# A change to a kernel

A Trainium2 kernel in Tile. Each change is traced through the code before it is run; then its result is given, and at the end why.

## The inputs

From the reference program:

~~~python
D_MODEL = 2048
BATCH = 1
SEQ = 512
DEPTH = 1
S5_GROUP = 16
S5_W = 3 * D_MODEL // 8
S5_GROUPS = S5_W // S5_GROUP
S5_STATE = 64
S5_CHUNK = 128
S5_DT_MIN = 0.001
S5_DT_MAX = 0.1
RWKV_HEAD = 64
RWKV_W = 5 * D_MODEL // 16
RWKV_HEADS = RWKV_W // RWKV_HEAD
RWKV_DECAY_LORA = 96
RWKV_AAA_LORA = 128
RWKV_MV_LORA = 64
RWKV_GATE_LORA = 256
RWKV_COLS = 3 * RWKV_W + RWKV_DECAY_LORA + RWKV_AAA_LORA + RWKV_GATE_LORA
RWKV_LNX_EPS = 64e-5
GLA_DV = 128
GLA_DK = 64
GLA_V = 5 * D_MODEL // 16
GLA_HEADS = GLA_V // GLA_DV
GLA_K = GLA_HEADS * GLA_DK
GLA_LORA = 16
GLA_TAU = 16.0
GLA_CHUNK = 64
GLA_COLS = 2 * GLA_K + 2 * GLA_V + GLA_LORA
N_BRANCH = 3
GATE_COLS = N_BRANCH * D_MODEL
IN_COLS = S5_W + RWKV_COLS + GLA_COLS + GATE_COLS
MIX_W = S5_W + RWKV_W + GLA_V
D_FF = 4 * D_MODEL
NORM_EPS = 1e-6
kernel_name = "hybrid_s5_rwkv7_gla_gated_trunk"
_first_inputs = setup_inputs
_narrow_inputs = setup_inputs
~~~

The reference program's inputs, by name, type and shape:

~~~text
x: float32 [1, 512, 2048]
norm_mix: float32 [1, 2048]
w_in: float32 [1, 2048, 11248]
gate_bias: float32 [1, 6144]
s5_lambda_re: float32 [1, 48, 64]
s5_lambda_im: float32 [1, 48, 64]
s5_log_step: float32 [1, 48]
s5_b_re: float32 [1, 48, 64, 16]
s5_b_im: float32 [1, 48, 64, 16]
s5_c_re: float32 [1, 48, 16, 64]
s5_c_im: float32 [1, 48, 16, 64]
s5_d: float32 [1, 768]
s5_glu_w: float32 [1, 768, 768]
s5_glu_b: float32 [1, 768]
rwkv_mu: float32 [1, 2400]
rwkv_w_lora: float32 [1, 96, 640]
rwkv_w0: float32 [1, 640]
rwkv_a_lora: float32 [1, 128, 640]
rwkv_a0: float32 [1, 640]
rwkv_g_lora: float32 [1, 256, 640]
rwkv_k_k: float32 [1, 640]
rwkv_k_a: float32 [1, 640]
rwkv_r_k: float32 [1, 640]
rwkv_lnx_w: float32 [1, 640]
rwkv_lnx_b: float32 [1, 640]
rwkv_vres_a: float32 [0, 2048, 64]
rwkv_vres_mu: float32 [0, 64]
rwkv_vres_b: float32 [0, 64, 640]
rwkv_vres_bias: float32 [0, 640]
gla_alpha_lora: float32 [1, 16, 320]
gla_alpha_bias: float32 [1, 320]
gla_norm_g: float32 [1, 640]
w_up: float32 [1, 2048, 2048]
w_out: float32 [1, 2048, 2048]
norm_mlp: float32 [1, 2048]
mlp_w1: float32 [1, 2048, 8192]
mlp_w2: float32 [1, 8192, 2048]
final_norm: float32 [2048]
~~~

## The kernel

This version passes the check below. Parts that the changes do not touch are left out, as marked.

~~~python
import math
import numpy as np
import concourse.bass as bass
import concourse.tile as tile
from concourse import mybir
F32 = mybir.dt.float32
F32R = mybir.dt.float32r
I32 = mybir.dt.int32
AF = mybir.ActivationFunctionType
ALU = mybir.AluOpType
PSUM = bass.MemoryType.PSUM
P = 128
T = 512
class K:
    def __init__(self, tc):
        self.tc = tc
        self.nc = tc.nc
    def ps(self, name):
        return self.psp.tile([P, 512], F32, name=name, tag="mx", bufs=self.psb)
    def mul(self, out, a, b, eng=None):
        (eng or self.nc.vector).tensor_tensor(out, a, b, ALU.mult)
    def add(self, out, a, b, eng=None):
        (eng or self.nc.vector).tensor_tensor(out, a, b, ALU.add)
    def sub(self, out, a, b, eng=None):
        (eng or self.nc.vector).tensor_tensor(out, a, b, ALU.subtract)
    def ts(self, out, a, s1, op0, s2=None, op1=None, eng=None):
        e = eng or self.nc.vector
        if op1 is None:
            e.tensor_scalar(out, a, s1, None, op0)
        else:
            e.tensor_scalar(out, a, s1, s2, op0, op1)
    def stt(self, out, a, s, b, op0, op1):
        self.nc.vector.scalar_tensor_tensor(out, a, s, b, op0, op1)
    def cmul(self, o_re, o_im, a_re, a_im, b_re, b_im, t1, t2, eng=None):
        self.mul(t1, a_re, b_re, eng)
        self.mul(t2, a_im, b_im, eng)
        self.mul(o_im, a_re, b_im, eng)
        self.sub(o_re, t1, t2, eng)
        self.mul(t1, a_im, b_re, eng)
        self.add(o_im, o_im, t1, eng)
    def s5_params(self, d_par, pool, keep):
        nc = self.nc
        NG = 48
        par = pool.tile([P, 3, NG], F32, name="s5par")
# ... lines 45 to 47 left out
        def new(dt=F32):
            n[0] += 1
            return pool.tile([P, NG], dt, name=f"s5s{n[0]}")
# ... lines 51 to 55 left out
        BIG = 12582912.0
# ... lines 57 to 83 left out
        NA = 2
        am = pool.tile([P, NA, NG], F32, name="s5am")
        nc.vector.tensor_copy(am[:, 0], a)
        self.ts(am[:, 1], a, 8.0, ALU.mult)
        y = pool.tile([P, NA, NG], F32, name="s5ey")
        em2 = pool.tile([P, NA, NG], F32, name="s5em")
# ... lines 90 to 99 left out
        r, r8 = new(), keep.tile([P, NG], F32, name="s5r8")
        self.ts(r, em, 1.0, ALU.add)
        self.ts(r8, em2[:, 1], 1.0, ALU.add)
        NT = 7
        def big(nm):
            return pool.tile([P, NT, NG], F32, name="s5b" + nm)
        TH = big("th")
# ... lines 107 to 140 left out
        pk = keep.tile([P, 2, NT - 1, NG], F32, name="s5ph")
# ... lines 142 to 155 left out
        cr, ci = keep.tile([P, NG], F32, name="s5cr"), keep.tile([P, NG], F32, name="s5ci")
# ... lines 157 to 164 left out
        LR = keep.tile([P, NG, 9], F32, name="s5LR")
        LI = keep.tile([P, NG, 9], F32, name="s5LI")
# ... lines 167 to 170 left out
        w1 = pool.tile([P, NG, 4], F32, name="s5w1")
        w2 = pool.tile([P, NG, 4], F32, name="s5w2")
# ... lines 173 to 178 left out
    def s5_batch(self, bt, zd, d_mat, pool, out):
        nc = self.nc
        S = self.s5
        gs = slice(4 * bt, 4 * bt + 4)
        LR, LI = S["LR"], S["LI"]
        G = nc.gpsimd
        def tl(nm, shape, bufs=2):
            return pool.tile(shape, F32, name=f"{nm}{bt}", tag=nm, bufs=bufs)
# ... lines 187 to 215 left out
        CO, SI = tl("s5CO", [P, 4, 64]), tl("s5SI", [P, 4, 64])
        G.memset(CO[:, :, 0:1], 1.0)
        G.memset(SI[:, :, 0:1], 0.0)
        tb1, tb2 = tl("s5tb1", [P, 4, 32]), tl("s5tb2", [P, 4, 32])
        for k in range(6):
# ... lines 221 to 224 left out
            self.cmul(CO[:, :, m:2 * m], SI[:, :, m:2 * m], CO[:, :, 0:m], SI[:, :, 0:m], br, bi,
                      tb1[:, :, 0:m], tb2[:, :, 0:m], G)
        U = tl("s5U", [P, 4, 64])
        f0 = 64 * (bt % 2)
        zv = zd[f0:f0 + 64].rearrange("(g i) (s c) -> i g s c", i=16, s=8)
        for k in range(8):
            nc.sync.dma_start(U[16 * k:16 * k + 16], zv[:, :, 7 - k, :])
        TT = tl("s5T", [P, 4, P])
        G.memset(TT, 0.0)
        yield 18
        ET = []
        for nm, E in (("s5ET1", E1), ("s5ET2", E2)):
# ... lines 237 to 243 left out
        pt = self.ps(f"s5kkp{bt}")
# ... lines 245 to 251 left out
        yield 2
        flat = lambda t: t.rearrange("p g c -> p (g c)")
        v4 = lambda p: p[:, 0:256].rearrange("p (g c) -> p g c", g=4)
        pe = [self.ps(f"s5e{bt}{q}") for q in range(2)]
# ... lines 256 to 267 left out
        self.mul(x1[:, :, 1:64], CO[:, :, 0:63], st[:, :, 0:63])
        self.stt(x2[:, :, 1:64], st[:, :, 0:63], -1.0, SI[:, :, 0:63], ALU.mult, ALU.mult)
        yield 7
        py = self.ps(f"s5y{bt}")
        for g in range(4):
            o = py[:, g * 64:(g + 1) * 64]
# ... lines 274 to 278 left out
        yd = self.dr.tile([64, T], F32, name=f"s5yd{bt}")
# ... lines 280 to 283 left out
    def s5_out(self, d_glu, zd, yd, pool, store):
        nc = self.nc
        CG = 2 * math.sqrt(2 / math.pi)
        def tl(nm, j, bufs=1):
            return pool.tile([P, T], F32, name=f"{nm}{j}", tag=nm, bufs=bufs)
        ge, hl = [], []
        for j in range(6):
            y, z, t = tl(f"s5o{j}", ""), tl("s5oz", j, 2), tl("s5ot", j, 2)
            for q in range(2):
                nc.sync.dma_start(y[64 * q:64 * q + 64], yd[2 * j + q])
            nc.sync.dma_start(z, zd[j])
            self.stt(y, z, self.col("s5_d", j), y, ALU.mult, ALU.add)
            nc.scalar.activation(t, y, AF.Square)
            self.ts(t, t, 0.044715, ALU.mult, 1.0, ALU.add)
            self.mul(t, t, y)
            nc.scalar.activation(t, t, AF.Sigmoid, scale=CG)
            self.mul(y, y, t)
            hi = pool.tile([P, T], F32R, name=f"s5h{j}")
            lo = pool.tile([P, T], F32R, name=f"s5l{j}")
            self.hl(y, hi, lo)
            ge.append(y)
            hl.append((hi, lo))
            yield 6
        yield -1
        for j in range(6):
            pt = self.gps(f"glu{j}")
            yield from self.gemm(f"glu{j}", d_glu[j], [(pt, 6)], hl)
            t, o = tl("s5ot", f"b{j}", 2), tl("s5oz", f"b{j}", 2)
            nc.scalar.activation(t, pt, AF.Sigmoid, bias=self.col("glu_b", j))
            vc = lambda a: a.rearrange("p (t c) -> p c t", t=8)
            self.mul(o.rearrange("p (c t) -> p c t", t=8), vc(ge[j]), vc(t))
            store(j, o)
    def shift(self, z, mu, omm, name, pool, out=None):
        nc = self.nc
        sh = pool.tile([P, T + 1], F32, name="sh" + name, tag="sh", bufs=2)
        nc.gpsimd.memset(sh[:, 0:1], 0.0)
        nc.scalar.activation(sh[:, 1:T + 1], z, AF.Copy, scale=mu)
        if out is None:
            out = pool.tile([P, T], F32, name="zs" + name, tag="zs", bufs=4)
        self.stt(out, z, omm, sh[:, 0:T], ALU.mult, ALU.add)
        return out
    def rsq(self, v, y, t):
        nc = self.nc
        nc.scalar.activation(t, v, AF.Ln)
        nc.scalar.activation(y, t, AF.Exp, scale=-0.5)
        self.mul(t, y, y)
        self.mul(t, t, v)
        self.ts(t, t, -0.5, ALU.mult, 1.5, ALU.add)
        self.mul(y, y, t)
    def rwkv_prep(self, i, r, k, vp, tw, ta, pool, hold, dn, done):
        nc = self.nc
        v = vp[:, 64:64 + T]
        C = math.exp(-0.5)
        def tl(nm, shape=(P, T), bufs=1):
            return pool.tile(list(shape), F32, name=f"{nm}{i}", tag=nm, bufs=bufs)
# ... lines 339 to 341 left out
        nc.scalar.activation(sgm, pw, AF.Sigmoid, bias=self.col("w0", i))
# ... lines 343 to 345 left out
        nc.scalar.activation(a, pa, AF.Sigmoid, bias=self.col("a0", i))
# ... lines 347 to 354 left out
        sq = tl("rsq")
        nc.scalar.activation(sq, k, AF.Square, scale=self.col("k_k", i))
        yield 3
        pk = self.ps(f"pk{i}")
        nc.tensor.matmul(pk, self.bones, sq, start=True, stop=True)
# ... lines 360 to 365 left out
        BK = tl("rBK", (P, 8, P))
        AR = hold.tile([P, 8, P], F32, name=f"rAR{i}", tag="rAR", bufs=1)
# ... lines 368 to 380 left out
        bon = hold.tile([P, T], F32, name=f"bon{i}", tag="bon", bufs=1)
        self.mul(bon, pb, v)
        eL = hold.tile([P, 8], F32, name=f"eL{i}", tag="reL", bufs=1)
        nc.vector.tensor_copy(eL, v8(E1)[:, :, 63])
        BKT = hold.tile([P, 8, P], F32, name=f"BKT{i}", tag="rBKT", bufs=1)
        SAV = hold.tile([P, 8, P], F32, name=f"SAV{i}", tag="rSAV", bufs=1)
# ... lines 387 to 396 left out
        SC = hold.tile([P, 16, P], F32, name=f"rSC{i}", tag="rSC", bufs=1)
# ... lines 398 to 408 left out
        done(dict(AR=AR, bon=bon, eL=eL, BKT=BKT, SAV=SAV, SC=SC))
    def rwkv_inverse(self, dn, dx, pool, n=80):
        nc = self.nc
        N = pool.tile([n, 64, 64], F32, name="rN")
        tmp = pool.tile([n, 1024], F32, name="rNt")
        nc.sync.dma_start(N, dn)
        for j in range(62, 0, -1):
            w = 63 - j
            t = tmp[:, 0:j * w].rearrange("u (a b) -> u a b", a=j)
            self.mul(t, N[:, 0:j, j:j + 1].broadcast_to([n, j, w]), N[:, j:j + 1, j + 1:64].broadcast_to([n, j, w]))
            self.add(N[:, 0:j, j + 1:64], N[:, 0:j, j + 1:64], t)
            yield 1
        nc.vector.memset(N.rearrange("u s t -> u (s t)")[:, 0::65], 1.0)
        nc.sync.dma_start(dx, N)
    def rwkv_chain(self, i, q, dx, tg, pool, store):
        nc = self.nc
        def tl(nm, shape=(P, T), bufs=1):
            return pool.tile(list(shape), F32, name=f"{nm}{i}", tag=nm, bufs=bufs)
        AR, SC, BKT, SAV, eL = q["AR"], q["SC"], q["BKT"], q["SAV"], q["eL"]
        XT = tl("rXT", (64, 16, 64), 2)
        nc.sync.dma_start(XT, dx[16 * i:16 * i + 16].rearrange("u s t -> s u t"))
        S = tl("rS", (P, 8, P), 2)
        nc.gpsimd.memset(S, 0.0)
        for c in range(8):
            pr = self.ps(f"prh{i}{c}")
            if c:
                nc.tensor.matmul(pr[0:64, 0:P], AR[:, c, 0:64], S[:, c, :], start=True, stop=False)
            for h in range(2):
                nc.tensor.matmul(pr[0:64, 64 * h:64 * h + 64], SC[64:128, 8 * h + c, 0:64], SAV[64:128, c, 64 * h:64 * h + 64],
                                 start=not c, stop=(not c) or h == 1)
            rh = tl("rrh", (64, P), 4)
            nc.vector.tensor_copy(rh, pr[0:64, 0:P])
            yield 2
            pu = self.ps(f"pu{i}{c}")
            for h in range(2):
                nc.tensor.matmul(pu[0:64, 64 * h:64 * h + 64], XT[:, 8 * h + c, :], rh[:, 64 * h:64 * h + 64],
                                 start=True, stop=True)
            nc.vector.tensor_copy(SAV[0:64, c, :], pu[0:64, 0:P])
            yield 2
            if c < 7:
                pn = self.ps(f"pn{i}{c}")
                nc.tensor.matmul(pn[:, 0:P], BKT[:, c, :], SAV[:, c, :], start=True, stop=True)
                for h in range(2):
                    hs = slice(64 * h, 64 * h + 64)
                    self.ts(S[hs, c + 1, hs], S[hs, c, hs], eL[hs, c:c + 1], ALU.mult)
                    self.stt(S[hs, c + 1, hs], pn[hs, hs], eL[hs, c:c + 1], S[hs, c + 1, hs], ALU.mult, ALU.add)
                yield 2
        py = self.ps(f"py{i}")
        for c in range(8):
            o = py[:, 64 * c:64 * c + 64]
            nc.tensor.matmul(o, S[:, c, :], AR[:, c, 64:128], start=True, stop=False)
            for h in range(2):
                nc.tensor.matmul(o[64 * h:64 * h + 64], SAV[:, c, 64 * h:64 * h + 64], SC[:, 8 * h + c, 64:128],
                                 start=False, stop=True)
        y = tl("ry", bufs=2)
        nc.scalar.copy(y, py)
        yield 2
        pm = self.ps(f"pm{i}")
        nc.tensor.matmul(pm, self.bones64, y, start=True, stop=True)
        self.sub(y, y, pm)
        sq = tl("rq1")
        nc.scalar.activation(sq, y, AF.Square)
        yield 8
        pv = self.ps(f"pvr{i}")
        nc.tensor.matmul(pv, self.bones64, sq, start=True, stop=True)
        var, rs = tl("rq2"), tl("rq3")
# ... lines 475 to 480 left out
        pg = self.ps(f"pg{i}")
        for kt in range(2):
            nc.tensor.matmul(pg, self.g_lora[:, kt, i * P:(i + 1) * P], tg[kt], start=kt == 0, stop=kt == 1)
        self.mul(y, y, pg)
        store(6 + i, y)
    LEVELS = (64, 32, 16, 8, 4, 2, 1)
    def gla_pair(self, i, q, k, za, vs, sil, outs, pool):
# ... lines 488 to 490 left out
        def tl(nm, shape=(P, T), bufs=1):
            return pool.tile(list(shape), F32, name=f"{nm}{i}", tag=nm, bufs=bufs)
# ... lines 493 to 500 left out
        nc.scalar.activation(t1, t1, AF.Ln, bias=1.0)
# ... lines 502 to 505 left out
        AT = [tl(f"glA{h}", (P, 4, P)) for h in range(heads)]
# ... lines 507 to 514 left out
        def level(m):
            nb = T // (2 * m)
            D, X = tl("glD", bufs=2)[0:n], tl("glX", bufs=3)[0:n]
            bv, Dv, Xv, kv, qv = (a.rearrange("p (a e t) -> p a e t", a=nb, e=2) for a in (b, D, X, k, q))
            ref = bv[:, :, 0, m - 1:m].broadcast_to([n, nb, m])
            self.sub(Dv[:, :, 0], ref, bv[:, :, 0])
            self.sub(Dv[:, :, 1], bv[:, :, 1], ref)
            nc.scalar.activation(D, D, AF.Exp, scale=1 / 16.)
            self.mul(Xv[:, :, 0], Dv[:, :, 0], kv[:, :, 0])
            self.mul(Xv[:, :, 1], Dv[:, :, 1], qv[:, :, 1])
            return X
        X = [level(self.LEVELS[0]), level(self.LEVELS[1])]
# ... lines 527 to 533 left out
        yield 12
        KT = tl("glKT", (P, 3, P))
        pt = self.ps(f"glkt{i}")
# ... lines 537 to 539 left out
        for l in range(len(self.LEVELS)):
# ... lines 541 to 549 left out
            if l == 0:
# ... lines 551 to 555 left out
                S = tl("glS", (P, 3, P))[0:n]
# ... lines 557 to 559 left out
            yield 3
# ... lines 561 to 585 left out
    def gla_vtok(self, h, v, pool):
        nc = self.nc
        pt = self.ps(f"glvt{h}")
        for c in range(4):
            nc.tensor.transpose(pt[:, c * P:c * P + P], v[:, c * P:c * P + P], self.ident)
        vt = pool.tile([P, 4, P], F32, name=f"glv{h}", tag="glv", bufs=2)
        nc.scalar.copy(vt, pt.rearrange("p (c q) -> p c q", c=4))
        return vt
    def gla_all(self, zdr, zad, d, pool, store):
        nc = self.nc
        Z = 25
        def ld(src, nm, bufs=2):
            t = pool.tile([P, T], F32, name=f"{nm}_{self.uid()}", tag=nm, bufs=bufs)
            nc.sync.dma_start(t, src)
            return t
        self.g_alpha = pool.tile([P, 320], F32, name="g_alpha")
        nc.sync.dma_start(self.g_alpha, d["g_alpha"])
        self.mask_g = pool.tile([P, 7, P], I32, name="mask_g")
        nc.sync.dma_start(self.mask_g, d["mask_g"])
        za = ld(zad, "za", 1)
        for i in range(3):
# ... lines 607 to 610 left out
            else:
                q, k = ld(zdr[Z + 4], "gzq"), pool.tile([P, T], F32, name="gk4", tag="gzk", bufs=2)
# ... lines 613 to 625 left out
D = 2048
NT = 16
LEVELS = K.LEVELS
class Trunk(K):
    GP = "g"
    def wtiles(self, name, src, n):
        nc = self.nc
        with self.tc.high_priority(self.wprio):
            raw = self.wp.tile([P, n * P], F32, name=f"wr{name}", tag="wraw", bufs=self.wraw)
            nc.sync.dma_start(raw, src)
            hi = self.wp.tile([P, n * P], F32R, name=f"wh{name}", tag="whi", bufs=self.whl)
            lo = self.wp.tile([P, n * P], F32R, name=f"wl{name}", tag="wlo", bufs=self.whl)
            nc.scalar.copy(hi, raw)
            self.sub(lo, raw, hi)
        return hi, lo
    def gemm(self, name, src, parts, rhs):
        nc = self.nc
        seq = []
        for ps, n in parts:
            seq += [(ps, k == 0, k == n - 1) for k in range(n)]
        for h0 in range(0, len(seq), 8):
            n = min(8, len(seq) - h0)
            hi, lo = self.wtiles(f"{name}_{h0}", src[:, h0 * P:(h0 + n) * P], n)
            for q in range(n):
                ps, first, last = seq[h0 + q]
                xh, xl = rhs[h0 + q]
                ws = slice(q * P, q * P + P)
                nc.tensor.matmul(ps, hi[:, ws], xh, start=first, stop=False)
                nc.tensor.matmul(ps, hi[:, ws], xl, start=False, stop=False)
                nc.tensor.matmul(ps, lo[:, ws], xh, start=False, stop=last)
                if q % 2:
                    yield 1
    def run(self, g):
        for _ in g:
            self.pump()
    def pump(self):
        if self.mixer is None:
            return
        if self.wait > 1:
            self.wait -= 1
            return
        self.wait = next(self.mixer, 0)
        if not self.wait:
            self.mixer = None
    def together(self, gens, width):
        gens = iter(gens)
        live = []
        while True:
            while len(live) < width:
                g = next(gens, None)
                if g is None:
                    break
                live.append([g, 0])
            if not live:
                return
            for e in list(live):
                e[1] -= 1
                if e[1] <= 0:
                    n = next(e[0], 0)
                    if n:
                        e[1] = n
                    else:
                        live.remove(e)
            yield 1
    def after(self, g, n):
        yield n
        yield from g
    def gps(self, name):
        return self.psp.tile([P, T], F32, name=name, tag="g", bufs=self.gb)
    def hl(self, x, hi, lo, eng=None):
        self.nc.scalar.copy(hi, x)
        self.sub(lo, x, hi, eng)
    def rnorm(self, acc, R, t):
        nc = self.nc
        pm = self.ps(f"pn_{self.uid()}")
        nc.tensor.matmul(pm, self.onesD, acc, start=True, stop=True)
        self.ts(acc, pm, 1e-6, ALU.add)
        self.rsq(acc, R, t)
    def uid(self):
        self._u = getattr(self, "_u", 0) + 1
        return self._u
    def main(self, d, out):
        nc, tc = self.nc, self.tc
        self.wprio = 100000
        self.wraw, self.whl = 3, 3
        self.gb, self.psb = 2, 6
        self.mixer, self.wait = None, 0
        with tc.tile_pool(name="const", bufs=1) as cp, \
                tc.tile_pool(name="s5par", bufs=1) as s5p, \
                tc.tile_pool(name="wts", bufs=1) as wp, \
                tc.tile_pool(name="acts", bufs=32) as ap, \
                tc.tile_pool(name="stage", bufs=3) as stg, \
                tc.tile_pool(name="psum", bufs=1, space=PSUM) as psp, \
                tc.tile_pool(name="dram", bufs=1, space=bass.MemoryType.DRAM) as dr:
            self.wp, self.psp, self.ap, self.stg, self.dr = wp, psp, ap, stg, dr
            def mixpool(name):
                return tc.tile_pool(name=name, bufs=1, reuse_waits="tile")
            pcol = cp.tile([P, NCOL], F32, name="pcol")
            nc.sync.dma_start(pcol, d["pcol"])
            cst = cp.tile([P, NCST], F32, name="cst")
# ... lines 726 to 730 left out
            omm = cp.tile([P, NMU], F32, name="omm")
            self.ts(omm, pcol[:, 0:NMU], -1.0, ALU.mult, 1.0, ALU.add)
            def col(n, i=0):
                if n.startswith("omm"):
                    j = COLS["mu" + n[3:]] + i
                    return omm[:, j:j + 1]
                j = COLS[n] + i
                return pcol[:, j:j + 1]
            self.col = col
            with tc.manual_schedule(engines={mybir.EngineType.PE}):
                R = cp.tile([P, T], F32, name="R")
                u = []
                with mixpool("xin") as xp:
                    acc = xp.tile([P, T], F32, name="acc")
                    for kt in range(NT):
                        xt = xp.tile([P, T], F32, name=f"x{kt}", tag="x", bufs=4)
                        nc.sync.dma_start(xt, d["xT"][kt])
                        xg = xp.tile([P, T], F32, name=f"xg{kt}", tag="xg", bufs=3)
                        self.ts(xg, xt, col("norm_mix", kt), ALU.mult)
                        hi = ap.tile([P, T], F32R, name=f"uh{kt}", tag="act")
                        lo = ap.tile([P, T], F32R, name=f"ul{kt}", tag="act")
                        self.hl(xg, hi, lo)
                        u.append((hi, lo))
                        sq = xp.tile([P, T], F32, name=f"sq{kt}", tag="sq", bufs=3)
# ... lines 755 to 759 left out
                    t = xp.tile([P, T], F32, name="rt")
                    self.rnorm(acc, R, t)
                def zgemm(j):
                    pt = self.gps(f"z{j}")
                    self.run(self.gemm(f"in{j}", d["w_in"][j], [(pt, NT)], u))
                    z = stg.tile([P, T], F32, name=f"zs{j}", tag="z")
                    if 19 <= j < 25:
                        cs = lambda a: a.rearrange("p (c s) -> p c s", s=8)
                        self.mul(z.rearrange("p (s c) -> p c s", s=8), cs(pt), cs(R))
                    else:
                        self.mul(z, pt, R)
                    return z
                def zspill(j):
                    z = zgemm(j)
                    t = dr.tile([P, T], F32, name=f"zd{j}")
                    nc.sync.dma_start(t, z)
                    return t
                zdr = {}
                dn = dr.tile([80, 64, 64], F32, name="dn")
                dx = dr.tile([80, 64, 64], F32, name="dx")
# ... lines 780 to 782 left out
                def ystore(j, t):
                    y = dr.tile([P, T], F32, name=f"y{j}")
                    nc.sync.dma_start(y, t)
                    yd[j] = y
                def prep_done(i):
                    def f(q):
                        sp = {}
                        for nm in ("AR", "BKT", "SAV", "SC", "bon", "eL"):
                            shape = list(q[nm].shape)
                            if nm == "SAV":
                                dt = dr.tile([64] + shape[1:], F32, name=f"d{nm}{i}")
                                nc.sync.dma_start(dt, q[nm][64:128])
                            else:
                                dt = dr.tile(shape, F32, name=f"d{nm}{i}")
                                nc.sync.dma_start(dt, q[nm])
                            sp[nm] = dt
                        spill[i] = sp
                    return f
                def chain(i, tg, rp):
                    q = {}
                    for nm in ("AR", "BKT", "SAV", "SC", "bon", "eL"):
                        shape = list(spill[i][nm].shape)
                        if nm == "SAV":
                            q[nm] = rp.tile([P] + shape[1:], F32, name=f"{nm}l{i}", tag="l" + nm, bufs=2)
                            nc.sync.dma_start(q[nm][64:128], spill[i][nm])
                        else:
                            q[nm] = rp.tile(shape, F32, name=f"{nm}l{i}", tag="l" + nm, bufs=2)
                            nc.sync.dma_start(q[nm], spill[i][nm])
                    yield 4
                    yield from self.rwkv_chain(i, q, dx, tg, rp, ystore)
                def mixers():
                    with mixpool("rinv") as ip:
                        with mixpool("s5a") as sp:
                            self.s5_params(d["s5par"], sp, s5p)
                        with mixpool("s5b") as sp:
                            while 24 not in zdr:
                                yield 1
                            yield from self.together(
                                [self.rwkv_inverse(dn, dx, ip),
                                 self.together([self.s5_batch(b, zdr[19 + b // 2], d["s5mat"], sp, s5y) for b in range(12)], 2)], 2)
                    while 39 not in zdr:
                        yield 1
                    with mixpool("gla") as gp:
                        yield from self.gla_all(zdr, zad, d, gp, ystore)
                    with mixpool("rchain") as rp:
                        tg = []
                        for q in range(2):
                            t = rp.tile([P, T], F32, name=f"tg{q}")
                            nc.sync.dma_start(t, tgd[q])
                            tg.append(t)
                        self.g_lora = rp.tile([P, 2, 640], F32, name="g_lora")
                        nc.sync.dma_start(self.g_lora, d["g_lora"])
                        yield from self.together([chain(i, tg, rp) for i in range(5)], 2)
                with mixpool("rprep") as rp:
                    self.w_lora = rp.tile([P, 640], F32, name="w_lora")
                    self.a_lora = rp.tile([P, 640], F32, name="a_lora")
# ... lines 839 to 841 left out
                    zad = dr.tile([P, T], F32, name="zad")
                    nc.sync.dma_start(zad, z)
                    lw = self.shift(z, col("mu_l"), col("omm_l"), "lw", rp)
                    tw = rp.tile([P, T], F32, name="tw")
                    nc.scalar.activation(tw, lw, AF.Tanh)
                    ta = rp.tile([P, T], F32, name="ta")
# ... lines 848 to 850 left out
                    for q in range(2):
# ... lines 852 to 854 left out
                        t = dr.tile([P, T], F32, name=f"tgd{q}")
                        nc.sync.dma_start(t, lg)
                        tgd.append(t)
                    for i in range(5):
                        rk = []
                        vp = rp.tile([P, 64 + T], F32, name=f"vp{i}", tag="vp", bufs=2)
# ... lines 861 to 865 left out
                        while self.mixer is not None:
                            self.pump()
                        self.mixer, self.wait = self.after(self.rwkv_prep(i, rk[0], rk[1], vp, tw, ta, rp, rp, dn, prep_done(i)), 3), 0
                    zdr[19] = zspill(19)
                    zdr[20] = zspill(20)
# ... lines 871 to 877 left out
                for j in range(48):
                    if j == 40:
                        while self.mixer is not None:
                            self.pump()
                        s5cp = mixpool("s5c")
                        s5o = self.s5_out(d["glu"], [zdr[19 + q] for q in range(6)], s5y, s5cp.__enter__(), ystore)
                        self.mixer, self.wait = iter(lambda: next(s5o), -1), 0
                    if j == 45:
                        while self.mixer is not None:
# ... lines 887 to 891 left out
                    z = stg.tile([P, T], F32, name=f"gz{j}", tag="z")
                    self.mul(z, pt, R)
                    nc.scalar.activation(z, z, AF.Sigmoid, bias=col("gate_b", j))
                    gd[j] = dr.tile([P, T], F32, name=f"gd{j}")
                    nc.sync.dma_start(gd[j], z)
                m = []
                with mixpool("merge") as mp:
                    yy = []
                    for j in range(NT):
                        t = mp.tile([P, T], F32, name=f"yl{j}", tag="yl", bufs=2)
                        nc.sync.dma_start(t, yd[j])
                        hi = mp.tile([P, T], F32R, name=f"yh{j}")
                        lo = mp.tile([P, T], F32R, name=f"yo{j}")
                        self.hl(t, hi, lo)
                        yy.append((hi, lo))
                    for j in range(NT):
                        gt = []
                        for q in range(3):
                            t = mp.tile([P, T], F32, name=f"gl{j}_{q}", tag=f"gl{q}", bufs=2)
# ... lines 911 to 918 left out
                        hi = ap.tile([P, T], F32R, name=f"mh{j}", tag="act")
                        lo = ap.tile([P, T], F32R, name=f"ml{j}", tag="act")
                        self.hl(gt[0], hi, lo)
                        m.append((hi, lo))
                with mixpool("mlp") as mp:
                    x1 = [mp.tile([P, T], F32, name=f"x1_{j}") for j in range(NT)]
                    hh = []
                    acc = mp.tile([P, T], F32, name="acc1")
                    tmp = mp.tile([P, T], F32, name="rt1")
                    for j in range(NT):
# ... lines 929 to 932 left out
                        hg = stg.tile([P, T], F32, name=f"hg{j}", tag="z")
                        self.ts(hg, x1[j], col("norm_mlp", j), ALU.mult)
                        if j < 11:
                            hi = mp.tile([P, T], F32R, name=f"hh{j}")
                            lo = mp.tile([P, T], F32R, name=f"ho{j}")
                        else:
                            hi = ap.tile([P, T], F32R, name=f"hh{j}", tag="act")
                            lo = ap.tile([P, T], F32R, name=f"ho{j}", tag="act")
# ... lines 941 to 944 left out
                        else:
                            sq = stg.tile([P, T], F32, name=f"sq1_{j}", tag="z")
# ... lines 947 to 949 left out
                    acc2 = mp.tile([P, T], F32, name="acc2")
                    for c in range(8):
                        aa = []
                        for q in range(8):
# ... lines 954 to 956 left out
                            t = stg.tile([P, T], F32, name=f"a{f}", tag="z")
# ... lines 958 to 960 left out
                            hi = ap.tile([P, T], F32R, name=f"ah{f}", tag="act")
                            lo = ap.tile([P, T], F32R, name=f"al{f}", tag="act")
                            self.hl(t, hi, lo)
                            aa.append((hi, lo))
                        for j in range(NT):
# ... lines 966 to 968 left out
                            if c == 7:
                                if j == 0:
                                    nc.scalar.activation(acc2, x1[j], AF.Square)
                                else:
                                    sq = stg.tile([P, T], F32, name=f"sq2_{j}", tag="z")
# ... lines 974 to 980 left out
_RW = ("w0", "a0", "k_k", "k_a", "r_k", "lnx_w", "lnx_b")
COLS, NCOL = {}, 0
# ... lines 983 to 986 left out
NMU = 19
CST, NCST = {}, 0
# ... lines 989 to 992 left out
def constants():
# ... lines 994 to 1005 left out
    return cst, mg
def slabs(w, kt):
    n = w.shape[1] // 128
    return np.ascontiguousarray(w.reshape(kt, 128, n, 128).transpose(2, 1, 0, 3)).reshape(n, 128, kt * 128)
def pack(i):
# ... lines 1011 to 1015 left out
    rw, gl, ga = 768, 768 + 2400, 768 + 2400 + 1936
# ... lines 1017 to 1039 left out
    r["g_lora"] = np.ascontiguousarray(i["rwkv_g_lora"][0].reshape(2, 128, 640).transpose(1, 0, 2))
# ... lines 1041 to 1051 left out
def kernel(**inputs):
# ... lines 1053 to 1057 left out
    d = {n[3:]: nc.dram_tensor(n, a.shape, mybir.dt.from_np(a.dtype), kind="ExternalInput").ap() for n, a in arrays.items()}
    out = nc.dram_tensor("out_0", (16, 128, 512), F32, kind="ExternalOutput").ap()
    with tile.TileContext(nc) as tc:
# ... lines 1061 to 1065 left out
~~~

## The check

Each version is built for the chip and then run in the instruction-level simulator with its race detector on. The run must end, and the outputs must be finite and agree with the reference within bounds. A version can fail by a data race, a semaphore race, a deadlock, NaN or inf, wrong values, a read of memory that it has not written, or a refusal by the build. The simulator fills memory that was never written with NaN and refuses most reads of bytes that still belong to an earlier tile. Tile gives a tile its slot at its first write; tiles of one tag take their slots in the order in which the code first writes them, while other ready work may be reordered; a deadlock over slots is found when the kernel is built. The race detector takes semaphore waits and drains, with what follows from them, as order. Queue order serves between TensorE's matmuls and transposes, except in the row-tile case below; on another engine it does not order a compute instruction's write after an earlier compute instruction's read, whatever the distance. It also counts as data races, when nothing orders them, two engines on one PSUM bank and 32-partition quadrant, reads included; two matmuls from different row tiles of one tiling mode into one bank and quadrant; and two Pool instructions in which different Q7 cores both read or both write the same 16 partitions, the cores being counted from each operand's start partition. A wait on an engine's compute instruction covers its earlier compute instructions. Most reads of SBUF or PSUM bytes last written under another tensor's name are refused, padding included.

## Change 1, to the kernel above

~~~diff
--- before.py
+++ after.py
@@ -176,7 +176,7 @@
             self.cmul(LR[:, :, m + 1:2 * m + 1], LI[:, :, m + 1:2 * m + 1],
                       LR[:, :, 1:m + 1], LI[:, :, 1:m + 1], br, bi, w1[:, :, :m], w2[:, :, :m])
         self.s5 = dict(LR=LR, LI=LI, ph=ph, r8=r8, cr=cr, ci=ci)
-    def s5_batch(self, bt, zd, d_mat, pool, out):
+    def s5_batch(self, bt, zdr, d_mat, pool, out):
         nc = self.nc
         S = self.s5
         gs = slice(4 * bt, 4 * bt + 4)
@@ -223,10 +223,12 @@
             br = pc[:, gs].unsqueeze(2).broadcast_to([P, 4, m])
             bi = psn[:, gs].unsqueeze(2).broadcast_to([P, 4, m])
             self.cmul(CO[:, :, m:2 * m], SI[:, :, m:2 * m], CO[:, :, 0:m], SI[:, :, 0:m], br, bi,
-                      tb1[:, :, 0:m], tb2[:, :, 0:m], G)
+                      tb1[:, :, 0:m], tb2[:, :, 0:m], G if k < 5 else nc.vector)
         U = tl("s5U", [P, 4, 64])
         f0 = 64 * (bt % 2)
-        zv = zd[f0:f0 + 64].rearrange("(g i) (s c) -> i g s c", i=16, s=8)
+        while 19 + bt // 2 not in zdr:
+            yield 1
+        zv = zdr[19 + bt // 2][f0:f0 + 64].rearrange("(g i) (s c) -> i g s c", i=16, s=8)
         for k in range(8):
             nc.sync.dma_start(U[16 * k:16 * k + 16], zv[:, :, 7 - k, :])
         TT = tl("s5T", [P, 4, P])
@@ -415,9 +417,10 @@
         for j in range(62, 0, -1):
             w = 63 - j
             t = tmp[:, 0:j * w].rearrange("u (a b) -> u a b", a=j)
-            self.mul(t, N[:, 0:j, j:j + 1].broadcast_to([n, j, w]), N[:, j:j + 1, j + 1:64].broadcast_to([n, j, w]))
-            self.add(N[:, 0:j, j + 1:64], N[:, 0:j, j + 1:64], t)
-            yield 1
+            with self.tc.high_priority(-self.low):
+                self.mul(t, N[:, 0:j, j:j + 1].broadcast_to([n, j, w]), N[:, j:j + 1, j + 1:64].broadcast_to([n, j, w]))
+                self.add(N[:, 0:j, j + 1:64], N[:, 0:j, j + 1:64], t)
+            yield 2
         nc.vector.memset(N.rearrange("u s t -> u (s t)")[:, 0::65], 1.0)
         nc.sync.dma_start(dx, N)
     def rwkv_chain(self, i, q, dx, tg, pool, store):
@@ -425,42 +428,51 @@
         def tl(nm, shape=(P, T), bufs=1):
             return pool.tile(list(shape), F32, name=f"{nm}{i}", tag=nm, bufs=bufs)
         AR, SC, BKT, SAV, eL = q["AR"], q["SC"], q["BKT"], q["SAV"], q["eL"]
-        XT = tl("rXT", (64, 16, 64), 2)
-        nc.sync.dma_start(XT, dx[16 * i:16 * i + 16].rearrange("u s t -> s u t"))
-        S = tl("rS", (P, 8, P), 2)
-        nc.gpsimd.memset(S, 0.0)
+        W = self.chw
+        S = None
+        py = self.ps(f"py{i}")
         for c in range(8):
             pr = self.ps(f"prh{i}{c}")
             if c:
-                nc.tensor.matmul(pr[0:64, 0:P], AR[:, c, 0:64], S[:, c, :], start=True, stop=False)
+                nc.tensor.matmul(pr[0:64, 0:P], AR[:, c, 0:64], S, start=True, stop=False)
             for h in range(2):
                 nc.tensor.matmul(pr[0:64, 64 * h:64 * h + 64], SC[64:128, 8 * h + c, 0:64], SAV[64:128, c, 64 * h:64 * h + 64],
                                  start=not c, stop=(not c) or h == 1)
-            rh = tl("rrh", (64, P), 4)
+            rh = tl("rrh", (64, P), 3)
             nc.vector.tensor_copy(rh, pr[0:64, 0:P])
-            yield 2
+            yield W
             pu = self.ps(f"pu{i}{c}")
             for h in range(2):
-                nc.tensor.matmul(pu[0:64, 64 * h:64 * h + 64], XT[:, 8 * h + c, :], rh[:, 64 * h:64 * h + 64],
+                nc.tensor.matmul(pu[0:64, 64 * h:64 * h + 64], SC[0:64, 8 * h + c, 0:64], rh[:, 64 * h:64 * h + 64],
                                  start=True, stop=True)
             nc.vector.tensor_copy(SAV[0:64, c, :], pu[0:64, 0:P])
-            yield 2
+            if c:
+                Sd = tl("rSd", (P, P), 3)
+                nc.vector.tensor_scalar(Sd, S, eL[:, c:c + 1], None, ALU.mult)
+            yield W
             if c < 7:
                 pn = self.ps(f"pn{i}{c}")
                 nc.tensor.matmul(pn[:, 0:P], BKT[:, c, :], SAV[:, c, :], start=True, stop=True)
+                S1 = tl("rS", (P, P), 6)
+                nc.gpsimd.memset(S1, 0.0)
                 for h in range(2):
                     hs = slice(64 * h, 64 * h + 64)
-                    self.ts(S[hs, c + 1, hs], S[hs, c, hs], eL[hs, c:c + 1], ALU.mult)
-                    self.stt(S[hs, c + 1, hs], pn[hs, hs], eL[hs, c:c + 1], S[hs, c + 1, hs], ALU.mult, ALU.add)
-                yield 2
-        py = self.ps(f"py{i}")
-        for c in range(8):
+                    if c:
+                        self.stt(S1[hs, hs], pn[hs, hs], eL[hs, c:c + 1], Sd[hs, hs], ALU.mult, ALU.add)
+                    else:
+                        self.ts(S1[hs, hs], pn[hs, hs], eL[hs, c:c + 1], ALU.mult)
             o = py[:, 64 * c:64 * c + 64]
-            nc.tensor.matmul(o, S[:, c, :], AR[:, c, 64:128], start=True, stop=False)
+            if c:
+                nc.tensor.matmul(o, S, AR[:, c, 64:128], start=True, stop=False)
             for h in range(2):
                 nc.tensor.matmul(o[64 * h:64 * h + 64], SAV[:, c, 64 * h:64 * h + 64], SC[:, 8 * h + c, 64:128],
-                                 start=False, stop=True)
-        y = tl("ry", bufs=2)
+                                 start=not c, stop=True)
+            if c < 7:
+                S = S1
+                yield W
+        y = tl("ry", bufs=1)
+        gl = tl("rgl", (P, 2, P))
+        nc.sync.dma_start(gl, q["gl"])
         nc.scalar.copy(y, py)
         yield 2
         pm = self.ps(f"pm{i}")
@@ -480,7 +492,7 @@
         yield 4
         pg = self.ps(f"pg{i}")
         for kt in range(2):
-            nc.tensor.matmul(pg, self.g_lora[:, kt, i * P:(i + 1) * P], tg[kt], start=kt == 0, stop=kt == 1)
+            nc.tensor.matmul(pg, gl[:, kt, :], tg[kt], start=kt == 0, stop=kt == 1)
         self.mul(y, y, pg)
         store(6 + i, y)
     LEVELS = (64, 32, 16, 8, 4, 2, 1)
@@ -531,7 +543,7 @@
                 cs = slice(c * P, c * P + P)
                 nc.tensor.matmul(pt[:, cs], k[hs, cs], q[hs, cs], start=True, stop=True)
             self.mul(AT[h], v4(pt), self.ident.unsqueeze(1).broadcast_to([P, 4, P]))
-        yield 12
+        yield 9
         KT = tl("glKT", (P, 3, P))
         pt = self.ps(f"glkt{i}")
         for c in range(3):
@@ -557,7 +569,7 @@
                 nc.vector.tensor_copy(S[:, 0], pd[0:n, 0:P])
                 for c in (1, 2):
                     self.stt(S[:, c], S[:, c - 1], eb[:, c:c + 1], pd[0:n, c * P:c * P + P], ALU.mult, ALU.add)
-            yield 3
+            yield 2
         po = [None, None]
         os = [None, None]
         sqs = [None, None]
@@ -707,6 +719,8 @@
     def main(self, d, out):
         nc, tc = self.nc, self.tc
         self.wprio = 100000
+        self.low = 6000
+        self.chw = 1
         self.wraw, self.whl = 3, 3
         self.gb, self.psb = 2, 6
         self.mixer, self.wait = None, 0
@@ -758,21 +772,28 @@
                             nc.scalar.activation(sq, xt, AF.Square)
                             self.add(acc, acc, sq, nc.gpsimd)
                     t = xp.tile([P, T], F32, name="rt")
+                    pz0 = self.gps("z0")
+                    self.run(self.gemm("in0", d["w_in"][0], [(pz0, NT)], u))
                     self.rnorm(acc, R, t)
+                with mixpool("s5a") as sp:
+                    self.s5_params(d["s5par"], sp, s5p)
                 def zgemm(j):
-                    pt = self.gps(f"z{j}")
-                    self.run(self.gemm(f"in{j}", d["w_in"][j], [(pt, NT)], u))
-                    z = stg.tile([P, T], F32, name=f"zs{j}", tag="z")
-                    if 19 <= j < 25:
-                        cs = lambda a: a.rearrange("p (c s) -> p c s", s=8)
-                        self.mul(z.rearrange("p (s c) -> p c s", s=8), cs(pt), cs(R))
-                    else:
-                        self.mul(z, pt, R)
+                    pt = pz0 if j == 0 else self.gps(f"z{j}")
+                    if j:
+                        self.run(self.gemm(f"in{j}", d["w_in"][j], [(pt, NT)], u))
+                    with tc.high_priority(self.wprio):
+                        z = stg.tile([P, T], F32, name=f"zs{j}", tag="z")
+                        if 19 <= j < 25:
+                            cs = lambda a: a.rearrange("p (c s) -> p c s", s=8)
+                            self.mul(z.rearrange("p (s c) -> p c s", s=8), cs(pt), cs(R))
+                        else:
+                            self.mul(z, pt, R)
                     return z
                 def zspill(j):
                     z = zgemm(j)
                     t = dr.tile([P, T], F32, name=f"zd{j}")
-                    nc.sync.dma_start(t, z)
+                    with tc.high_priority(self.wprio):
+                        nc.sync.dma_start(t, z)
                     return t
                 zdr = {}
                 dn = dr.tile([80, 64, 64], F32, name="dn")
@@ -800,26 +821,28 @@
                     return f
                 def chain(i, tg, rp):
                     q = {}
-                    for nm in ("AR", "BKT", "SAV", "SC", "bon", "eL"):
+                    for nm in ("SC", "SAV", "AR", "BKT", "bon", "eL"):
                         shape = list(spill[i][nm].shape)
                         if nm == "SAV":
-                            q[nm] = rp.tile([P] + shape[1:], F32, name=f"{nm}l{i}", tag="l" + nm, bufs=2)
+                            q[nm] = rp.tile([P] + shape[1:], F32, name=f"{nm}l{i}", tag="l" + nm, bufs=3)
                             nc.sync.dma_start(q[nm][64:128], spill[i][nm])
                         else:
-                            q[nm] = rp.tile(shape, F32, name=f"{nm}l{i}", tag="l" + nm, bufs=2)
-                            nc.sync.dma_start(q[nm], spill[i][nm])
-                    yield 4
+                            q[nm] = rp.tile(shape, F32, name=f"{nm}l{i}", tag="l" + nm, bufs=3)
+                            if nm == "SC":
+                                nc.sync.dma_start(q[nm][:, :, 64:128], spill[i][nm][:, :, 64:128])
+                                nc.sync.dma_start(q[nm][64:128, :, 0:64], spill[i][nm][64:128, :, 0:64])
+                                nc.sync.dma_start(q[nm][0:64, :, 0:64], dx[16 * i:16 * i + 16].rearrange("u s t -> s u t"))
+                            else:
+                                nc.sync.dma_start(q[nm], spill[i][nm])
+                    q["gl"] = d["g_lora"][i]
+                    yield 16 + 2 * (i % 3)
                     yield from self.rwkv_chain(i, q, dx, tg, rp, ystore)
                 def mixers():
                     with mixpool("rinv") as ip:
-                        with mixpool("s5a") as sp:
-                            self.s5_params(d["s5par"], sp, s5p)
                         with mixpool("s5b") as sp:
-                            while 24 not in zdr:
-                                yield 1
                             yield from self.together(
                                 [self.rwkv_inverse(dn, dx, ip),
-                                 self.together([self.s5_batch(b, zdr[19 + b // 2], d["s5mat"], sp, s5y) for b in range(12)], 2)], 2)
+                                 self.together([self.s5_batch(b, zdr, d["s5mat"], sp, s5y) for b in range(12)], 2)], 2)
                     while 39 not in zdr:
                         yield 1
                     with mixpool("gla") as gp:
@@ -830,9 +853,7 @@
                             t = rp.tile([P, T], F32, name=f"tg{q}")
                             nc.sync.dma_start(t, tgd[q])
                             tg.append(t)
-                        self.g_lora = rp.tile([P, 2, 640], F32, name="g_lora")
-                        nc.sync.dma_start(self.g_lora, d["g_lora"])
-                        yield from self.together([chain(i, tg, rp) for i in range(5)], 2)
+                        yield from self.together([chain(i, tg, rp) for i in range(5)], 3)
                 with mixpool("rprep") as rp:
                     self.w_lora = rp.tile([P, 640], F32, name="w_lora")
                     self.a_lora = rp.tile([P, 640], F32, name="a_lora")
@@ -877,8 +898,11 @@
                 s5o = None
                 for j in range(48):
                     if j == 40:
+                        n = 0
                         while self.mixer is not None:
                             self.pump()
+                            n += 1
+                        print("units left", n)
                         s5cp = mixpool("s5c")
                         s5o = self.s5_out(d["glu"], [zdr[19 + q] for q in range(6)], s5y, s5cp.__enter__(), ystore)
                         self.mixer, self.wait = iter(lambda: next(s5o), -1), 0
@@ -889,11 +913,12 @@
                         s5cp.__exit__(None, None, None)
                     pt = self.gps(f"gt{j}")
                     self.run(self.gemm(f"gt{j}", d["w_in"][40 + j], [(pt, NT)], u))
-                    z = stg.tile([P, T], F32, name=f"gz{j}", tag="z")
-                    self.mul(z, pt, R)
-                    nc.scalar.activation(z, z, AF.Sigmoid, bias=col("gate_b", j))
-                    gd[j] = dr.tile([P, T], F32, name=f"gd{j}")
-                    nc.sync.dma_start(gd[j], z)
+                    with tc.high_priority(self.wprio):
+                        z = stg.tile([P, T], F32, name=f"gz{j}", tag="z")
+                        self.mul(z, pt, R)
+                        nc.scalar.activation(z, z, AF.Sigmoid, bias=col("gate_b", j))
+                        gd[j] = dr.tile([P, T], F32, name=f"gd{j}")
+                        nc.sync.dma_start(gd[j], z)
                 m = []
                 with mixpool("merge") as mp:
                     yy = []
@@ -1037,7 +1062,7 @@
     r["pcol"] = np.ascontiguousarray(np.concatenate(pc).reshape(NCOL, 128).T)
     r["w_lora"] = np.concatenate([i["rwkv_w_lora"][0], np.zeros((32, 640), f)], 0)
     r["a_lora"] = i["rwkv_a_lora"][0]
-    r["g_lora"] = np.ascontiguousarray(i["rwkv_g_lora"][0].reshape(2, 128, 640).transpose(1, 0, 2))
+    r["g_lora"] = np.ascontiguousarray(i["rwkv_g_lora"][0].reshape(2, 128, 5, 128).transpose(2, 1, 0, 3))
     r["g_alpha"] = np.concatenate([np.zeros((96, 320), f), i["gla_alpha_lora"][0], np.zeros((16, 320), f)], 0)
     two = lambda a, b: np.concatenate([a, b], 0)
     lre, lim = i["s5_lambda_re"][0].T, i["s5_lambda_im"][0].T
~~~

### Trace

1. The diff in order.
   - `s5_batch`: takes `zdr` and polls for its key; the last `cmul` (k = 5) moves to VectorE.
   - `rwkv_inverse`: two ops per step under `high_priority(-self.low)`, and `yield 2`.
   - `rwkv_chain`: `XT` goes, SC[0:64, :, 0:64] replaces it; S becomes [P, P] tiles (`rS` 6, `rSd` 3); `rrh` 4 to 3; `ry` 2 to 1; new `rgl`; `py` is filled inside the c loop.
   - `gla_pair`: yields 12 to 9 and 3 to 2.
   - `main`: `low`, `chw`; `pz0` gemm ahead of `rnorm`; `s5_params` outside mixers; priorities.
   - `chain`: load tags 2 to 3, SC loaded in three pieces, delay `16 + 2 * (i % 3)`; `together` width 2 to 3.
   - A print; `g_lora` packed as [5, 128, 2, 128].

2. `s5_batch`. Could it read a `zdr` entry before it exists? `while 19 + bt // 2 not in zdr: yield 1` holds every batch, bt = 0 at key 19, bt = 11 at key 24. `f0` is 0 or 64 and the rearrange is unchanged. For k = 5, m = 32, so `tb1[:, :, 0:32]` fits [P, 4, 32]. The VectorE operands are all SBUF from partition 0, and Tile orders them after the GpSimd writes. Closed.

3. `rwkv_inverse`. A lower priority changes when the two ops run, not their dependencies on N and tmp. The memset and the DMA to `dx` still depend on N. Closed.

4. SC as the holder of the inverse. SC is [P, 16, P]. The pieces are [128, 16, 64] at columns 64:128, [64, 16, 64] at partitions 64:128 and columns 0:64, and `dx[16 * i:16 * i + 16]` as s u t = [64, 16, 64] at partitions 0:64. They are disjoint and cover the tile. `SC[0:64, 8 * h + c, 0:64]` gives the former `XT[:, 8 * h + c, :]`, on partitions 0:64 like `rh`. `dx` is written by `nc.sync.dma_start(dx, N)` in a mixer stage that ends before chains begin. Closed.

5. State recurrence. At c = 0 the old S was zero, so S1 = pn * eL matches. At c = 3, Sd = S * eL[:, 3] and S1 = pn * eL + Sd, the old formula. Off-diagonal blocks come from `memset(S1, 0.0)`. `S = S1` follows the `o` matmul, which therefore reads the current state. Closed.

6. `py` bits. For c = 0, `start=not c` is True for both h, but h = 0 writes partitions 0:64 and h = 1 writes 64:128, in different quadrants, so neither clears the other's. For c > 0 the S matmul starts over all 128 partitions and both h add. By the Trainium skill's PSUM page a start clears bits, not data, so finished 64-column blocks survive. Each block's group is issued without a yield between its matmuls. Closed.

7. PSUM slots, tag `mx`, 6 slots. Three chains hold three `py`; `pr`, `pu`, `pn` are drained straight after being written. Three slots circulate, which suffices by itself.

8. `rS`, `rSd`, `rrh`. Each chain holds one Sd and one rh across one yield, three chains, three slots. For S a chain holds two within the segment that makes S1 and one otherwise, so four at most against six. Closed.

9. `ry`, one slot. `y = tl("ry", bufs=1)` is first written by `nc.scalar.copy(y, py)` and last used by `self.mul(y, y, pg)` and the store's DMA. Do two chains overlap here? `together` starts chains 0, 1, 2 on one tick with delays 16, 18, 20. With W = 1, c = 0..6 take three yields each and c = 7 takes two: 23 ticks. Counted from the start:
   - chain 0: copy into y at 39, `pm` after `yield 2` at 41, `pv` after `yield 8` at 49, `pg` after the printed `yield 4` at 53 or later.
   - chain 1: copy at 41, `pm` at 43.
   - chain 2: copy at 43, `pm` at 45.

10. Follow chain 1. Its copy at 41 needs the only `ry` slot, held by chain 0 until `mul(y, y, pg0)` and the store. That mul needs the `pg0` matmul, traced at 53. Chain 1's `pm1` at 43 reads `y1`. The body is under `manual_schedule(engines={mybir.EngineType.PE})`, so TensorE keeps code order: pm0, pm1, pm2, pv0, ..., pg0. Hence pm1 waits y1, y1 waits release of y0, y0 waits pg0, and pg0 is behind pm1. A cycle.

11. Could TensorE order be loosened and save it? `pm1`, `pv0` and `pg0` are all `self.ps` tiles of tag `mx`, first written in code order. pg0's first write may not precede pm1's, so the same cycle arises through the tag. Could the omitted lines before `pg` release y early? The printed `self.mul(y, y, pg)` uses y after them, and an extra yield only widens the gap. The base had `ry` at 2 with width 2, one slot per live chain; the change has 1 with width 3.

12. `rq1`, one slot. sq1 waits for pv0 at 49, while pv1 comes at 51; pm2 at 45 does not read sq1. This tag alone makes no cycle. `rgl`, also one slot: chain 1's DMA waits for pg0, and its first TensorE reader pg1 comes after pg0. No cycle alone.

13. `pz0` holds one of two `g` slots until `zgemm(0)`; other z tiles can use the second, as each is drained by its own mul. The order of `zgemm` calls is partly left out, but no printed line makes a cycle.

14. `g_lora`: `reshape(2, 128, 5, 128).transpose(2, 1, 0, 3)` makes `d["g_lora"][i]` [128, 2, 128], matching `rgl` and the old slice i * P. Closed. Space in `rchain`: loads grow by 22 KiB per partition, while XT, the old S, g_lora, one ry and one rrh give back about 23.5 and the new tiles add 5.5, a small growth whose total with the outer pools cannot be formed.

15. Weighing. The arithmetic, bits and layouts hold. The single `ry` slot shared by three chains two ticks apart closes a cycle through pm1 and pg0, on every schedule, both by TensorE order and by `mx` order. The forecast is a deadlock over slots, found while the kernel is built.

Verdict before the run: it deadlocks (chance of passing: 4 in 100).

### Result

The version deadlocked.

~~~text
DeadlockException: Deadlock detected!
Tile rgl1_8245 (needed by I-8246, InstDMACopy from kernel.py::475) is waiting for a slot of tag 'rgl' of pool 'rchain' (bufs=1); all of that tag's slots are held by rgl0_8188.
Tile bonl3_8443 (needed by I-8444, InstDMACopy from kernel.py::836) is waiting for a slot of tag 'lbon' of pool 'rchain' (bufs=3); all of that tag's slots are held by bonl0_7399, bonl1_7413, bonl2_7427.
Tile whgt20_0_8397 (needed by I-8399, InstTensorCopy from kernel.py::650) is waiting for a slot of tag 'whi' of pool 'wts' (bufs=3); all of that tag's slots are held by whgt18_8_8226, whgt19_0_8298, whgt19_8_8333.
Tile rS3_8814 (needed by I-8815, InstMemset from kernel.py::457) is waiting for a slot of tag 'rS' of pool 'rchain' (bufs=6); all of that tag's slots are held by rS2_8217, rS3_8629, rS3_8679, rS3_8748, rS4_8704, rS4_8775.
Tile ry1_8244 (needed by I-8247, InstTensorCopy from kernel.py::476) is waiting for a slot of tag 'ry' of pool 'rchain' (bufs=1); all of that tag's slots are held by ry0_8187.
Tile wrgt21_8_8551 (needed by I-8552, InstDMACopy from kernel.py::647) is waiting for a slot of tag 'wraw' of pool 'wts' (bufs=3); all of that tag's slots are held by wrgt20_0_8395, wrgt20_8_8479, wrgt21_0_8521.
If the tiles on a line above must be live at the same time, raise bufs= for their tag or give some of them another tag.
  line 1085, in kernel: with tile.TileContext(nc) as tc:
~~~

## Trying a fix

Step 10 found it: ry1_8244, wanted by I-8247, meets tag 'ry' with bufs=1 held by ry0_8187. Two slots would leave chain 2's pm2 at tick 45 ahead of pg0. Each chain needs its own y; its BKT, idle after c = 6, provides this without more space.

~~~diff
--- before.py
+++ after.py
@@ -471,5 +471,5 @@
                 S = S1
                 yield W
-        y = tl("ry", bufs=1)
+        y = BKT.rearrange("p c q -> p (c q)")[:, 0:T]
         gl = tl("rgl", (P, 2, P))
         nc.sync.dma_start(gl, q["gl"])
~~~

Three lBKT slots serve three live chains, so pm1 and pm2 no longer wait for pg0. Tile orders the copy into BKT after its last matmul, and chain 3's load after chain 0's store. rgl and rq1 release in chain order. The pool shrinks by 2 KiB, since ry goes. What remains is a space total with unprinted tiles, left-out uses of y, rq2 and rq3, and any race that the deadlock hid. Chance of passing: 72 in 100.

The patched version passed the check.

The run confirms that a private y for each chain removes the deadlock, and that `rgl`, `rq1` and the unchanged `rS` need no mending; the patched version was not run on a chip. It cures the fault and keeps width 3. It gives up an early release: BKT's `lBKT` slot is now held until the store, not until c = 6. Three `ry` slots would be another place, with 4 KiB more than the failing version, not run.

## Why change 1 failed

With TensorE kept in code order, a tag has too few slots when a later chain's matmul that reads its own tile of the tag is traced before a matmul that the holder's release needs: the earlier-traced matmul waits for a slot that only the one behind it can free. For `ry`, `pm1` and `pm2` are both traced before `pg0`, so each of the three live chains needs its own slot. Living across a yield is not enough by itself: `rq1` and `rgl` do so with one slot, and their readers come in chain order. The rule comes from the slot order of the check, `manual_schedule(engines={mybir.EngineType.PE})` and the message. Before the change, `ry` had two slots for a `together` of width 2.

On a chip. The build stops while the instructions are being ordered, so no program exists and nothing reaches a chip.

The trace in hindsight. Steps 9 to 11 decided it, and their counts hold. One count falls short: step 8 allows four live `rS` tiles at most and two per chain, which holds in code order only. The message shows all six slots held, three by `rS3` tiles, likely because the `S1` memsets need no matmul and ran ahead while TensorE was stuck. The message shows `ry0_8187` still held; that the left-out lines between `pv` and `pg` release no `ry` slot rests, as in step 11, on the printed `self.mul(y, y, pg)` after them. Step 12 found that `rgl` and `rq1` close no cycle alone; the patched version, which keeps both at one slot, bears that out. Step 14 could not form the space total; the patched version fits, with 2 KiB less in the pool than the failing one. Step 13 rested partly on left-out `zgemm` calls.

To carry over. When a change widens the number of interleaved generators or lowers a tag's `bufs`, count the live holders per tag across the yields, and check whether an instruction that the holder's release needs sits behind the waiter's reader on an engine kept in code order.
